# A change to a kernel

A Trainium2 kernel in raw Bass. Each change is traced through the code before it is run; then its result is given, and at the end why.

## The inputs

From the reference program:

~~~python
D_MODEL = 1024
BATCH = 1
SEQ = 512
DEPTH = 2
GRID_W = 64
CTX_LEN = 256
NA_HEAD_DIM = 64
NA_HEADS = (D_MODEL // 2) // NA_HEAD_DIM
NA_WIDTH = NA_HEADS * NA_HEAD_DIM
NA_WIN_H = 8
NA_WIN_W = 16
NA_QBLK_W = 16
NA_KBLK_W = 32
RET_HEAD_DIM = 128
RET_HEADS = (D_MODEL // 2) // RET_HEAD_DIM
RET_WIDTH = RET_HEADS * RET_HEAD_DIM
RET_CHUNK = 128
MIX_WIDTH = NA_WIDTH + RET_WIDTH
IN_COLS = 3 * NA_WIDTH + 5 * RET_WIDTH
ROPE_BASE = 10000.0
N_EXPERTS = 32
N_GROUPS = 8
EXPERTS_PER_GROUP = N_EXPERTS // N_GROUPS
TOP_K = 2
D_FF_EXPERT = D_MODEL // 2
MOE_BLOCK = 128
NORM_EPS = 1e-6
NEG_INF = -1e30
kernel_name = 'hybrid_na_retention_moe_dit'
_drawn_inputs = setup_inputs
def setup_inputs(seed: int = 0) -> dict:
    key = jax.random.key(seed)
    ks = jax.random.split(key, 20)
    f32 = jnp.float32
    nrm = lambda k, shape, s: jax.random.normal(k, shape, f32) * s
    base_decay = np.log(-np.log(1.0 - 2.0 ** (-5.0 - np.arange(RET_HEADS)))).astype(np.float32)
    return {
        'x': nrm(ks[0], (BATCH, SEQ, D_MODEL), 1.0),
        'c': nrm(ks[1], (BATCH, D_MODEL), 1.0),
        'ctx': nrm(ks[2], (BATCH, CTX_LEN, D_MODEL), 1.0),
        'c_ctx': nrm(ks[3], (D_MODEL,), 1.0),
        'ada_w': nrm(ks[4], (DEPTH, D_MODEL, 6 * D_MODEL), 0.5 * D_MODEL ** -0.5),
        'ada_b': nrm(ks[5], (DEPTH, 6 * D_MODEL), 0.02),
        'norm_mix_w': 1.0 + nrm(ks[6], (DEPTH, D_MODEL), 0.02),
        'norm_ffn_w': 1.0 + nrm(ks[7], (DEPTH, D_MODEL), 0.02),
        'w_in': nrm(ks[8], (DEPTH, D_MODEL, IN_COLS), D_MODEL ** -0.5),
        'na_q_norm': 1.0 + nrm(ks[9], (DEPTH, NA_HEAD_DIM), 0.02),
        'na_k_norm': 1.0 + nrm(ks[10], (DEPTH, NA_HEAD_DIM), 0.02),
        'na_rpb': nrm(ks[11], (DEPTH, NA_HEADS, 2 * NA_WIN_H - 1, 2 * NA_WIN_W - 1), 0.02),
        'ret_decay': jnp.asarray(base_decay)[None, None, :] + nrm(ks[12], (DEPTH, 2, RET_HEADS), 0.05),
        'w_out': nrm(ks[13], (DEPTH, MIX_WIDTH, D_MODEL), MIX_WIDTH ** -0.5),
        'router_w': nrm(ks[14], (D_MODEL, N_EXPERTS), D_MODEL ** -0.5),
        'router_bias': nrm(ks[15], (N_EXPERTS,), 0.01),
        'exp_w_gate': nrm(ks[16], (DEPTH, N_EXPERTS, D_MODEL, D_FF_EXPERT), D_MODEL ** -0.5),
        'exp_w_up': nrm(ks[17], (DEPTH, N_EXPERTS, D_MODEL, D_FF_EXPERT), D_MODEL ** -0.5),
        'exp_w_down': nrm(ks[18], (DEPTH, N_EXPERTS, D_FF_EXPERT, D_MODEL), D_FF_EXPERT ** -0.5),
    }
def setup_inputs(seed=0):
    import zlib
    import numpy as np
    out = dict(_drawn_inputs(seed))
    spreads = {}
    factors = {'na_q_norm': 8.0, 'na_k_norm': 8.0, 'na_rpb': 21.483}
    for name, (base, spread) in spreads.items():
        noise = np.random.default_rng([zlib.crc32(name.encode()), seed]).standard_normal(out[name].shape)
        drawn = base * np.exp(spread * noise) if base else spread * noise
        out[name] = __import__('jax').numpy.asarray(drawn.astype(out[name].dtype))
    for name, factor in factors.items():
        out[name] = (out[name] * factor).astype(out[name].dtype)
    return out
~~~

## The kernel

This version passes the check below. Parts that the changes do not touch are left out, as marked.

~~~python
from contextlib import ExitStack
import math
import numpy as np
import concourse.bass as bass
from concourse import mybir
F32 = mybir.dt.float32
F32R = mybir.dt.float32r
I32 = mybir.dt.int32
ACT = mybir.ActivationFunctionType
ALU = mybir.AluOpType
AX = mybir.AxisListType
P = 128
DEPTH, D, SEQ, CTX = 2, 1024, 512, 256
ROWS, COLS = 8, 64
KD = D // P
LAT = SEQ // P
NT = (SEQ + CTX) // P
TOK = SEQ + CTX
NAH, NAD = 8, 64
RH, RD = 4, 128
# ... lines 21 to 30 left out
EPS = 1e-6
RET_EPS = 1e-5
K = 256
W_SLOTS = [0, 16 * K]
TURN_AT = 7
QA, KA, VA = 32 * K, 44 * K, 56 * K
QB, KB, VB, GF, GB = 74 * K, 86 * K, 98 * K, 110 * K, 122 * K
# ... lines 38 to 52 left out
def build(nc, A):
    stack = ExitStack()
    with stack:
        def sb(name, shape, dt=F32):
            return stack.enter_context(nc.sbuf_tensor(name, shape, dt))
        def sem(name):
            return stack.enter_context(nc.semaphore(name))
        def dram(name, shape, dt=F32):
            return nc.dram_tensor(name, shape, dt).ap()
        X = sb("X", [P, NT, D])
        hT = sb("hT", [P, KD, TOK])
# ... lines 64 to 66 left out
        bc = [sb(f"bc{i}", [P, D]) for i in range(4)]
# ... lines 68 to 77 left out
        PS = [stack.enter_context(nc.psum_tensor(f"PS{i}", [P, 512], F32)) for i in range(8)]
# ... lines 79 to 82 left out
        neghalf = cut(32)
        ss = cut(8)
        msq = cut(8)
        rstd = cut(8)
        lnscale = cut(1)
        decay = cut(DEPTH * 2 * RH)
# ... lines 89 to 100 left out
        wgt = cut(2 * NT)
# ... lines 102 to 107 left out
        def area(off, shape):
            n = int(np.prod(shape))
            names = "abc"[:len(shape)]
            v = arena[:, off:off + n]
            if len(shape) > 1:
                pat = f"p ({' '.join(names)}) -> p {' '.join(names)}"
                v = v.rearrange(pat, **{names[i]: shape[i] for i in range(len(shape))})
            return v
# ... lines 116 to 123 left out
        normw = area(QB, (D,))
        hrow1 = [area(QB + (1 + i) * D, (D,)) for i in range(2)]
        junk = [area(QB + (3 + i) * D, (D,)) for i in range(2)]
# ... lines 127 to 141 left out
        dec = [area(12 * K + i * 512, (512,)) for i in range(4)]
        Wd = [area(32 * K + i * D, (2, SEQ)) for i in range(3)]
        mix_gate = [area(44 * K + i * D, (D,)) for i in range(2)]
        wo0 = area(56 * K, (KD, CH))
        dctx = bc[3][:, 0:1024].rearrange("p (a b c) -> p a b c", a=2, b=2)
        ofb = [bc[2][:, 0:512], bc[2][:, 512:1024]]
        mixT = area(QB, (4, TOK))
        hT2 = area(16 * K, (KD, TOK))
        wo1 = area(0, (KD, CH))
        otmp = [area(52 * K + i * 512, (512,)) for i in range(2)]
        wg = [area(s * 48 * K, (KD, FF)) for s in range(2)]
        wu = [area(s * 48 * K + 16 * K, (KD, FF)) for s in range(2)]
        wd = [area(s * 48 * K + 32 * K, (4, D)) for s in range(2)]
        hrow2 = [area(98 * K + t * D, (D,)) for t in range(NT)]
        normw2 = area(122 * K, (D,))
        junk2 = [area(126 * K, (D,)), area(130 * K, (D,))]
        xg = [area(96 * K + s * D, (D,)) for s in range(2)]
        yb = area(104 * K, (D,))
        th = area(108 * K, (FF,))
        act = area(110 * K, (FF,))
# ... lines 162 to 167 left out
        x_hi = split("x_hi", arena_at + 4 * 112 * K, [KD, P])
        x_lo = split("x_lo", arena_at + 4 * 116 * K, [KD, P])
        a_hi = split("a_hi", arena_at + 4 * 120 * K, [4, P])
# ... lines 171 to 179 stand in the diff
        second = tabs[:, 64:64 + NBLK]
        y_idx = tabs[:, 128:129].bitcast(I32)
        y_place = tabs[:, 192:192 + NBLK + 1].bitcast(I32)
        r_at = [0]
        def rt(shape):
            n = int(np.prod(shape))
            i, o = divmod(r_at[0], D)
            if o + n > D:
                i, o = i + 1, 0
            r_at[0] = i * D + o + n
            v = bc[i][:, o:o + n]
# ... lines 191 to 195 left out
        route_t = {n: rt(shape) for n, shape in dict(
            score=(NT, NE), ssel=(NT, NE), pairs=(NT * NG, 6), gsum=(NT, NG), gmax=(NT,), gcand=(NT, NG),
            gfirst=(NT,), ing=(NT, NG), pen=(NT, NG), ms=(NT, NE), top=(NT,), cand=(NT, NE), M=(NT, NE),
            before=(NT + 1, NE), extra=(NE,), zero=(NE,), ovinc=(NE,), ovb=(NE,), count=(NE,), ovcmp=(NOV, NE),
            ovexp=(NOV,), npair=(1,), oh=(2 * NT, NE), tmp=(2 * NT, NE), first=(2 * NT,), s=(2 * NT,),
            rank=(2 * NT,), full=(2 * NT,), q=(2 * NT,), r=(2 * NT,), pos=(2 * NT,), ov=(2 * NT,), e=(2 * NT,),
            blk=(2 * NT,), qcmp=(2 * NT, NT - 1)).items()}
        route_t["in_blk"] = area(128 * K, (2 * NT, NBLK))
        in_row = area(122 * K, (2 * NT, P))
        row_no, blk_no = tabs[:, 256:256 + P], tabs[:, 256 + P:256 + P + NBLK]
        mod_d = [dram(f"mod_d{l}", (3, P, CH)) for l in range(DEPTH)]
        h_d = dram("h_d", (TOK, D))
        y_d = dram("y_d", (2 * TOK, D))
        cc_in = sem("cc_in")
        const_in = sem("const_in")
        x_in = sem("x_in")
# ... lines 212 to 217 stand in the diff
        act_step = sem("act_step")
        pool_step = sem("pool_step")
        pe_step = sem("pe_step")
        N_CONST = 12
        NAMES = """ada_in0 ada_in1 ada_done rows_in mod_rows mod_out
# ... lines 223 to 229 stand in the diff
        wg_in0 wg_in1 wu_in0 wu_in1 wd_in0 wd_in1 whi_ready wlo_ready w_used
# ... lines 231 to 243 stand in the diff
            def link(ins):
                ins.then_inc(s, 1)
                steps[which] += 1
                eng.wait_ge(s, steps[which])
            return link
        def meet(eng, who):
            meetings[who] = meetings.get(who, 0) + 1
            eng.drain().then_inc(met, 1)
            eng.wait_ge(met, 5 * meetings[who])
        def tiles(l):
            return NT if l < DEPTH - 1 else LAT
        KIND = ["norm", "norm", "v", "rope", "rope", "v", "gate", "gate"]
        def proj_units(l):
            full = [1, 2, 4, 5]
            return [(c, t) for c in range(8) for t in range(NT if l < DEPTH - 1 or c in full else LAT)]
# ... lines 259 to 264 left out
        def ada_pieces(l):
            own = [(l, r, k) for r in range(0 if l == 0 else 1, 3) for k in range(KD)]
            return own + ([(l + 1, 0, k) for k in range(KD)] if l < DEPTH - 1 else [])
# ... lines 268 to 311 left out
        def _(sp):
# ... lines 313 to 320 left out
            def store_rows(l, q):
                ll, r, _ = ada_pieces(l)[q * KD]
# ... lines 323 to 327 left out
            sp.dma_start(cc, A["cc"]).then_inc(cc_in, 16)
            sp.dma_start(rows[:, 0, :], A["ada_b"][0]).then_inc(S(0, "rows_in"), 16)
            for t in range(NT):
# ... lines 331 to 333 left out
                sp.dma_start(X[:, t, :], src).then_inc(x_in, 16)
            for p in range(NT, ada_start(0)):
                piece(0, p)
            const(ident[:, :], A["ident"])
            const(upper[:, :], A["upper"])
            const(decay, A["ret_decay"].rearrange("a b c -> (a b c)").partition_broadcast(P))
            const(rw[:, :, :], A["router_w"].rearrange("(k p) n -> p k n", p=P))
            const(rbias, A["router_bias"].partition_broadcast(P))
            const(rev8, A["rev8"].partition_broadcast(P))
            const(rev32, A["rev32"].partition_broadcast(P))
            const(ovidx, A["ovidx"].partition_broadcast(P))
            const(ints[:, 0:NE], A["first_blocks"].partition_broadcast(P))
            const(less_none, A["assign_ids"])
            for n, name in enumerate(("na_q_norm", "na_k_norm")):
                const(nag[:, 2 * n:2 * n + 2, :].rearrange("p a b -> p (a b)"),
                      A[name].rearrange("a b -> (a b)").partition_broadcast(P))
            for l in range(DEPTH):
                w_in = A["w_in"][l].rearrange("(k p) n -> p k n", p=P)
                def load_win(c):
                    sp.dma_start(win[c % 2], w_in[:, :, c * CH:(c + 1) * CH]).then_inc(S(l, f"win{c % 2}"), 16)
                if l == 0:
                    store_rows(0, 0)
                    sp.wait_ge(S(l, "mod_out"), 16)
                    for n, (i, q) in enumerate(((0, 1), (0, 0), (1, 1), (1, 0))):
                        load_mod(0, bc[n][:, :], i, q).then_inc(S(l, "modb_in"), 16)
                    sp.dma_start(normw, A["norm_mix_w"][l].partition_broadcast(P)).then_inc(S(l, "modb_in"), 16)
                load_win(0)
                sp.dma_start(cosF, A["cos_t"]).then_inc(S(l, "tab_in"), 16)
# ... lines 362 to 367 stand in the diff
                load_win(1)
                units = proj_units(l)
# ... lines 370 to 376 left out
                for _, what, n in sorted(todo, key=lambda x: x[0]):
# ... lines 378 to 388 left out
                    if what == "bias_high":
                        sp.wait_ge(S(l, "trow_done"), sum(needs_row(u) for u in units))
                        sp.dma_start(mask, A["na_mask"]).then_inc(S(l, "mask_in"), 16)
                        for h in (5, 6):
                            sp.dma_start(bias[h], A["rpb"][l][h]).then_inc(S(l, "bias_in0"), 16)
                    if what == "bias_low":
                        sp.wait_ge(S(l, "proj_done"), last[6])
                        for h in range(5):
                            sp.dma_start(bias[h], A["rpb"][l][h]).then_inc(S(l, "bias_in1"), 16)
                    if what == "bias_top":
                        sp.wait_ge(S(l, "proj_done"), last[7])
                        sp.dma_start(bias[7], A["rpb"][l][7]).then_inc(S(l, "bias_in2"), 16)
                        sp.dma_start(delta[0], A["delta"][0]).then_inc(S(l, "delta_in"), 16)
# ... lines 402 to 404 left out
                sp.dma_start(delta[1], A["delta"][1]).then_inc(S(l, "delta_in2"), 16)
                sp.dma_start(dctx, A["delta_ctx"]).then_inc(S(l, "delta_in2"), 16)
# ... lines 407 to 412 left out
                sp.wait_ge(S(l, "w_mult"), 2 * len(ret_steps(l)))
                sp.dma_start(wo1, wo[:, :, CH:D]).then_inc(S(l, "wo_in1"), 16)
                sp.wait_ge(S(l, "ret_norm"), len(ret_groups(l)))
                for n, (i, q) in enumerate(((0, 4), (0, 3), (1, 4), (1, 3))):
                    load_mod(l, bc[n][:, :], i, q).then_inc(S(l, "g_in"), 16)
                sp.dma_start(normw2, A["norm_ffn_w"][l].partition_broadcast(P)).then_inc(S(l, "g_in"), 16)
# ... lines 419 to 421 left out
                def expert_up(s, e):
                    sp.dma_start(wu[s], A["exp_w_up"][l, e].rearrange("(k p) n -> p k n", p=P))\
                        .then_inc(S(l, f"wu_in{s}"), 16)
                def expert_down(s, e):
                    sp.dma_start(wd[s], A["exp_w_down"][l, e].rearrange("(k p) n -> p k n", p=P))\
                        .then_inc(S(l, f"wd_in{s}"), 16)
                for t in range(tiles(l)):
                    sp.wait_ge(S(l, "g_row"), t + 1)
                    sp.dma_start(h_d[t * P:(t + 1) * P, :], hrow2[t]).then_inc(S(l, "h_out"), 16)
                sp.wait_ge(S(l, "logit_done"), tiles(l))
# ... lines 432 to 435 left out
                sp.wait_ge(S(l, "h_out"), 16 * tiles(l))
                meet(sp, "sp")
# ... lines 438 to 448 left out
                for i in range(2):
                    load_mod(l, ffn_gate[i], i, 5).then_inc(S(l, "gb_in"), 16)
                if l < DEPTH - 1:
# ... lines 452 to 473 stand in the diff
            link(pool.memset(ones[:, :], 1.0))
# ... lines 475 to 483 stand in the diff
                        b = n % 2
                        n += 1
                        pool.wait_ge(S(l, "qk_ms_ready"), n)
                        pool.tensor_tensor(qk_rs[:, b * NAH:(b + 1) * NAH], qk_ms[:, b * NAH:(b + 1) * NAH],
                                           neghalf[:, 0:NAH], ALU.pow).then_inc(S(l, "qk_rs_ready"), 1)
# ... lines 489 to 495 left out
                meet(pool, "pool")
# ... lines 497 to 508 left out
                meet(pool, "pool")
                for g in range(len(ret_groups(l))):
                    pool.wait_ge(S(l, "hvar_ready"), g + 1)
                    pool.tensor_tensor(hrstd, hvar, neghalf[:, 0:8], ALU.pow).then_inc(S(l, "hrstd_ready"), 1)
# ... lines 513 to 516 left out
                pool.wait_ge(S(l, "logit_done"), tiles(l))
                pool.wait_ge(S(l, "h_out"), 16 * tiles(l))
# ... lines 519 to 530 left out
                meet(pool, "pool")
                n_pairs = pool.value_load(ints[0:1, 79:80], min_val=NE // 2, max_val=NBLK // 2 - 1)
                def store(b):
# ... lines 534 to 537 left out
                    pool.indirect_dma_start(y_d, bass.IndirectOffsetOnAxis(ap=y_idx, axis=0), yb, None,
                                            bounds_check=2 * TOK - 1, oob_is_err=False)\
                        .then_inc(S(l, "y_out"), 16)
                    pool.wait_ge(S(l, "y_out"), 16 * b + 16)
# ... lines 542 to 547 left out
                        gather(s, bass.ds(b + 2, 1), i + 2)
                        store(b)
                store(2 * n_pairs)
# ... lines 551 to 557 stand in the diff
                    pool.drain()
        @block.tensor
        def _(pe):
            for l in range(DEPTH):
# ... lines 562 to 577 left out
                def rows_to_T(t, row, banks, done, evac):
                    for half in range(2):
                        u = 2 * t + half
                        if u >= len(banks):
                            pe.wait_ge(evac, u - len(banks) + 1)
                        for i in range(4):
                            c = (half * 4 + i) * P
# ... lines 585 to 587 left out
                def turn_h(t):
                    pe.wait_ge(S(l, "hrow_ready"), t + 1)
# ... lines 590 to 607 left out
                for n, (c, t) in enumerate(units):
# ... lines 609 to 611 left out
                    if c == 0:
                        pe.wait_ge(S(l, "hT_ready"), 2 * t + 2)
                    elif n == n_c0:
                        pe.wait_ge(S(l, "hT_ready"), 2 * NT)
# ... lines 616 to 635 left out
                def scores(n):
                    hp, j, e, ranges, _, _ = nu[n]
# ... lines 638 to 658 left out
                def values(n):
                    hp, j, _, _, tiles_, _ = nu[n]
# ... lines 661 to 680 left out
                def ret_scores(m):
                    g, a, r, qts, kt, _ = steps_r[m]
                    w = len(qts) * P
                    if m >= 2:
                        pe.wait_ge(S(l, "w_mult"), 2 * (m - 1))
                    pe.matmul(PS[m % 2][:, 0:w], kbT[:, r, kt * P:(kt + 1) * P],
                              qbT[:, r, qts[0] * P:qts[0] * P + w], start=True, stop=True)\
                        .then_inc(S(l, "st_done"), 1)
                ret_scores(0)
                for m, (g, a, r, qts, kt, end) in enumerate(steps_r):
                    if m + 1 < len(steps_r):
                        ret_scores(m + 1)
                    pe.wait_ge(S(l, "w_mult"), 2 * m + 2)
                    if a == 0 and g >= 3:
                        pe.wait_ge(S(l, "ret_norm"), g - 2)
# ... lines 696 to 700 left out
                    mm.then_inc(S(l, "w_used_r"), 1)
                nt = tiles(l)
# ... lines 703 to 716 left out
                pe.wait_ge(S(l, "w_mult"), 2 * len(steps_r))
                pe.wait_ge(S(l, "ret_norm"), len(ret_groups(l)) - 2)
# ... lines 719 to 721 left out
                pe.wait_ge(S(l, "ret_norm"), len(ret_groups(l)))
# ... lines 723 to 728 left out
                for c in range(2):
                    if c == 1:
                        pe.wait_ge(S(l, "wo_in1"), 16)
                    for t in range(nt):
# ... lines 733 to 737 left out
                        project_out(c, t, range(4 if n < LAT else 0, KD)).then_inc(S(l, "op_done"), 1)
# ... lines 739 to 760 left out
                def unit(b, u, hi, lo, banks, start, stop):
# ... lines 762 to 765 left out
                    for i, (x, w) in enumerate(products):
# ... lines 767 to 770 left out
                        for k in range(2):
                            one = banks[0] is banks[1]
# ... lines 773 to 776 left out
                pe.wait_ge(S(l, "xg_in0"), 16)
# ... lines 778 to 780 left out
                with pe.Fori(0, n_pairs) as i:
                    for s in range(2):
# ... lines 783 to 797 left out
                        turn_x(o, 1).then_inc(S(l, f"xg_used{o}"), 1)
                        pe.wait_ge(S(l, "ahi_ready"), b + 1)
                        pe.wait_ge(S(l, "y_copied"), 2 * b + 2)
# ... lines 801 to 807 stand in the diff
        @block.scalar
        def _(act_e):
            link = chain(act_e, "act", act_step)
            act_e.wait_ge(cc_in, 16)
            act_e.activation(cth, cc, ACT.Tanh, scale=0.5).then_inc(sc_tanh, 1)
# ... lines 813 to 824 stand in the diff
                        act_e.wait_ge(S(l, "tr_done"), u + 1)
                        act_e.activation(hT[:, 4 * half:4 * half + 4, t * P:(t + 1) * P],
                                         PS[6 + half][:, :].rearrange("p (a b) -> p a b", a=4), ACT.Copy)\
                            .then_inc(S(l, "hT_ready"), 1)
                units = proj_units(l)
                n_row = counted(units, needs_row)
                n_norm = counted(units, lambda u: KIND[u[0]] == "norm")
                def evac_row(n):
                    if n < 0 or not needs_row(units[n]):
                        return
                    c, t = units[n]
                    m = n_row[n] - 1
                    dst = {0: qaT, 1: kaT, 3: qbT, 4: kbT}[c]
                    act_e.wait_ge(S(l, "trow_done"), m + 1)
                    act_e.activation(dst[:, :, t * P:(t + 1) * P],
                                     PS[4 + m % 2][:, :].rearrange("p (a b) -> p a b", a=4), ACT.Copy)\
                        .then_inc(S(l, "trow_evac"), 1)
                evac_h(0)
                evac_h(1)
                for n in range(len(units) + 2):
                    if n < len(units):
                        c, t = units[n]
                        kind = KIND[c]
                        if kind == "gate" and KIND[units[n - 1][0]] != "gate":
                            act_e.wait_ge(S(l, "ada_done"), len(ada_pieces(l)))
# ... lines 850 to 852 left out
                        if kind == "norm":
# ... lines 854 to 856 left out
                            act_e.activation(sqbuf[m % 2], PS[n % 4][:, :], ACT.Square).then_inc(S(l, "act_rel"), 1)
                        elif kind == "v":
                            act_e.activation({2: va, 5: vb}[c][:, t, :], PS[n % 4][:, :], ACT.Copy)\
                                .then_inc(S(l, "act_rel"), 1)
                        elif kind == "gate":
                            act_e.activation({6: gf, 7: gb}[c][:, t, :], PS[n % 4][:, :], ACT.Tanh, scale=0.5)\
                                .then_inc(S(l, "act_rel"), 1)
                    evac_row(n - 2)
                    if n + 2 < NT:
                        evac_h(n + 2)
                meet(act_e, "act_e")
                nu = na_units(l)
                def evac_p(n):
                    w = len(nu[n][4])
                    act_e.wait_ge(S(l, "pt_done"), n + 1)
                    if n >= 2:
                        act_e.wait_ge(S(l, "pv_done"), n // 2)
                    act_e.activation(pT[n % 2][:, 0:w, :],
                                     PS[3 + n % 2][:, 0:w * P].rearrange("p (a b) -> p a b", a=w), ACT.Copy)\
                        .then_inc(S(l, "pt_evac"), 1)
                for n in range(len(nu) + 6):
                    if 2 <= n < len(nu) + 2:
                        evac_p(n - 2)
                    if n < len(nu):
                        hp, j, e, ranges, _, _ = nu[n]
                        w = sum(k for _, k in ranges)
# ... lines 883 to 885 left out
                        act_e.activation(pexp[n % 2][:, 0:w], PS[S_BANKS[n % 4]][:, 0:w], ACT.Exp,
                                         bias=negmax[:, n % 4:n % 4 + 1], accum_out=rsum[:, n:n + 1])\
                            .then_inc(S(l, "p_ready"), 1)
                    for o, (hp, t0, w, last_unit) in enumerate(na_outputs(l)):
                        if n == last_unit + 5:
                            act_e.wait_ge(S(l, "pv_done"), (last_unit + 1) // 2)
                            act_e.activation(mixT_na[:, hp, t0 * P:(t0 + w) * P], PS[5 + o % 2][:, 0:w * P], ACT.Copy)\
# ... lines 893 to 899 stand in the diff
                        act_e.wait_ge(S(l, "delta_in2"), 32)
                    for d in range(2):
                        if m >= 2:
                            act_e.wait_ge(S(l, "w_mult"), 2 * m + d - 3)
                        src = delta[a // 3][:, a % 3, d, :] if qts[0] == 0 else dctx[:, d, a, :]
                        lg = decay[:, (l * 2 + d) * RH + r:(l * 2 + d) * RH + r + 1]
                        act_e.activation(dec[(2 * m + d) % 4][:, 0:w], src, ACT.Exp, bias=lnscale, scale=lg)\
                            .then_inc(S(l, "dec_ready"), 1)
                nt = tiles(l)
                for t in range(nt):
                    act_e.wait_ge(S(l, "mt_done"), t + 1)
                    act_e.activation(mixT[:, :, t * P:(t + 1) * P],
                                     PS[2 + t % 4][:, :].rearrange("p (a b) -> p a b", a=4), ACT.Copy)\
                        .then_inc(S(l, "mt_evac"), 1)
                for n in range(nt + 2):
                    if n >= 2:
                        t = n - 2
                        for half in range(2):
                            act_e.wait_ge(S(l, "g_tr"), 2 * t + half + 1)
                            act_e.activation(hT2[:, 4 * half:4 * half + 4, t * P:(t + 1) * P],
                                             PS[2 + half][:, :].rearrange("p (a b) -> p a b", a=4), ACT.Copy)\
                                .then_inc(S(l, "g_hT"), 1)
                    if n < nt:
                        act_e.wait_ge(S(l, "x_upd"), nt + n + 1)
                        if n >= 2:
                            act_e.wait_ge(S(l, "g_ss"), n - 1)
                        act_e.activation(junk2[n % 2], X[:, n, :], ACT.Square, accum_out=ss[:, n:n + 1])\
                            .then_inc(S(l, "g_ss"), 1)
                act_e.wait_ge(S(l, "logit_done"), nt)
# ... lines 929 to 947 left out
                with act_e.Fori(0, n_pairs) as i:
                    for s in range(2):
                        o = 1 - s
                        b = 2 * i + s
                        def high(u):
# ... lines 953 to 955 left out
                            act_e.activation(w_hi[u % 3][:, :, :], raw(s, u), ACT.Copy).then_inc(S(l, "whi_ready"), 1)
# ... lines 957 to 962 left out
                        act_e.activation(th, PS[2][:, :], ACT.Tanh, scale=0.5).then_inc(S(l, "th_ready"), 1)
# ... lines 964 to 968 left out
                        act_e.activation(a_hi[:, :, :], PS[4][:, :].rearrange("p (a b) -> p a b", a=4), ACT.Copy)\
# ... lines 970 to 972 left out
                        high(10)
                        high(11)
# ... lines 975 to 991 stand in the diff
            def route(l):
                T = tiles(l)
                v = {}
                for n, a in route_t.items():
                    per = {NT: T, NT + 1: T + 1, 2 * NT: 2 * T, NT * NG: T * NG}.get(a.shape[1], a.shape[1])
# ... lines 997 to 999 left out
                def ts(out, a, x, op, y=None, op2=None):
                    link(dve.tensor_scalar(out, a, x, y, op, op2) if op2 is not None
                         else dve.tensor_scalar(out, a, x, None, op))
                def red(out, a, op):
                    link(dve.tensor_reduce(out, a, AX.X, op))
# ... lines 1005 to 1042 left out
                    i = dve.tensor_tensor(v["before"][:, t + 1, :], v["before"][:, t, :], v["M"][:, t, :], ALU.add)
# ... lines 1044 to 1079 left out
                numbers = less_none.rearrange("p (k t) -> p k t", k=2)[:, :, 0:T].unsqueeze(3)\
                    .broadcast_to([P, 2, T, NBLK])
                tt(kte(v["in_blk"]), kte(v["in_blk"]), numbers, ALU.mult)
# ... lines 1083 to 1105 left out
                .then_inc(sc_ready, 1)
            dve.wait_ge(S(0, "rows_in"), 16)
            dve.wait_ge(S(0, "ada_done"), KD)
# ... lines 1109 to 1135 stand in the diff
                def row_free(n):
                    m = n_row[n] - 1
                    if m >= 2:
                        dve.wait_ge(S(l, "trow_done"), m - 1)
                    return rowbuf[m % 2]
                def norm_front(n):
# ... lines 1142 to 1144 left out
                    link(dve.tensor_reduce(qk_ss[:, o], sqbuf[b].rearrange("p (h d) -> p h d", h=NAH), AX.X, ALU.add))
                    dve.tensor_scalar(qk_ms[:, o], qk_ss[:, o], 1.0 / NAD, EPS, ALU.mult, ALU.add)\
# ... lines 1147 to 1157 left out
                def rope(n):
# ... lines 1159 to 1161 left out
                    if t >= LAT:
# ... lines 1163 to 1235 left out
                def head_norm(g, part):
# ... lines 1237 to 1239 left out
                    if part == 0:
                        dve.wait_ge(S(l, "w_used_r"), ret_end(l, g))
                    if part == 2:
                        dve.wait_ge(S(l, "hrstd_ready"), g + 1)
# ... lines 1244 to 1257 left out
                    if part == 1:
                        dve.tensor_scalar(hvar, mv.rearrange("p (a b) -> p a b", b=2)[:, :, 1], RET_EPS, 4.0,
                                          ALU.add, ALU.mult).then_inc(S(l, "hvar_ready"), 1)
# ... lines 1261 to 1264 left out
                    if part == 3:
                        dve.tensor_tensor(mix[:, qts[0]:qts[0] + n, r * RD:(r + 1) * RD],
                                          ofb[0][:, 0:n * P].rearrange("p (a b) -> p a b", a=n),
                                          ofb[1][:, 0:n * P].rearrange("p (a b) -> p a b", a=n), ALU.add)\
                            .then_inc(S(l, "ret_norm"), 1)
                link(dve.memset(mv, 0.0))
                for m, (g, a, r, qts, kt, _) in enumerate(ret_steps(l)):
                    w = len(qts) * P
                    for d in range(2):
                        dve.wait_ge(S(l, "st_done"), m + 1)
                        dve.wait_ge(S(l, "dec_ready"), 2 * m + d + 1)
                        if m >= 3:
                            dve.wait_ge(S(l, "w_used_r"), m - 2)
                        dve.tensor_tensor(Wd[m % 3][:, d, 0:w], PS[m % 2][:, 0:w], dec[(2 * m + d) % 4][:, 0:w],
                                          ALU.mult).then_inc(S(l, "w_mult"), 1)
# ... lines 1280 to 1289 left out
                nt = tiles(l)
# ... lines 1291 to 1294 left out
                def ffn_row(t):
# ... lines 1296 to 1299 left out
                    dve.tensor_tensor(hrow2[t], hrow2[t], bc[b][:, :], ALU.add).then_inc(S(l, "g_row"), 1)
# ... lines 1301 to 1319 left out
                def low_x(half):
                    o = slice(4 * half, 4 * half + 4)
                    low(x_lo[:, o, :], PS[half][:, :].rearrange("p (a b) -> p a b", a=4), x_hi[:, o, :], "xlo_ready")
                for half in range(2):
                    dve.wait_ge(S(l, "xhi_ready"), half + 1)
                    low_x(half)
                with dve.Fori(0, n_pairs) as i:
                    for s in range(2):
# ... lines 1328 to 1346 left out
                        dve.wait_ge(S(l, "xhi_ready"), 2 * b + 4)
                        low_x(1)
# ... lines 1349 to 1365 stand in the diff
    col, row = tok // ROWS, tok % ROWS
    time = row * COLS + col
    freqs = 10000.0 ** (-np.arange(32, dtype=np.float64) / 32)
    ang = np.stack([row[:, None] * freqs, col[:, None] * freqs], axis=1)
    cos = np.repeat(np.cos(ang)[:, :, None, :], 2, axis=2).reshape(LAT, P, RD)
    sin = np.sin(ang).reshape(LAT, P, 64)
# ... lines 1372 to 1377 left out
    delta = np.stack([fwd, bwd]).reshape(2, NT, P, SEQ).transpose(2, 0, 1, 3)
# ... lines 1379 to 1386 left out
    return {
# ... lines 1388 to 1392 left out
        "assign_ids": (np.arange(2 * NT)[None] * P + np.arange(P)[:, None] - NO_ROW).astype(f),
# ... lines 1394 to 1424 left out
~~~

## The check

Each version is built for the chip and then run in the instruction-level simulator with its race detector on. The run must end, and the outputs must be finite and agree with the reference within bounds. A version can fail by a data race, a semaphore race, a deadlock, NaN or inf, wrong values, a read of memory that it has not written, or a refusal by the build. The simulator fills memory that was never written with NaN and refuses most reads of bytes that still belong to an earlier tile.

## Change 1, to the kernel above

~~~diff
--- before.py
+++ after.py
@@ -171,9 +171,9 @@
         a_lo = split("a_lo", arena_at + 4 * 122 * K, [4, P])
         w_hi = [split(f"w_hi{i}", hT_at + 4 * i * D, [2, FF]) for i in range(3)]
         w_lo = [split(f"w_lo{i}", hT_at + 4 * (3 + i) * D, [2, FF]) for i in range(3)]
-        y1 = [area(2 * i * D, (D,)) for i in range(NT)]
-        y2 = [area((2 * i + 1) * D, (D,)) for i in range(NT)]
-        z = [area((2 * NT + i) * D, (D,)) for i in range(2)]
+        y_at = [QA + i * D for i in range(10)] + [94 * K, 98 * K]
+        y1 = [area(y_at[2 * i], (D,)) for i in range(NT)]
+        y2 = [area(y_at[2 * i + 1], (D,)) for i in range(NT)]
         ffn_gate = [area(124 * K + i * D, (D,)) for i in range(2)]
         assign = ints[:, 80:80 + NBLK]
         token = tabs[:, 0:NBLK].bitcast(I32)
@@ -212,6 +212,7 @@
         pool_passed = sem("pool_passed")
         out_done = sem("out_done")
         sc_tanh = sem("sc_tanh")
+        lg_ready = sem("lg_ready")
         sc_ready = sem("sc_ready")
         decay_exp = sem("decay_exp")
         dve_step = sem("dve_step")
@@ -223,7 +224,7 @@
         modb_in next_in ss_done ms_ready rstd_ready hrow_ready tr_done hT_ready
         win0 win1 proj_done act_rel gate_rel qk_ms_ready qk_rs_ready row_ready trow_done trow_evac
         vshift tab_in delta_in2 mask_in bias_in0 bias_in1 bias_in2 bias_ready s_done nm_ready qz_first qz_more p_ready diag_ready pt_done pt_evac pv_done o_evac
-        delta_in lg_ready st_done dec_ready w_mult w_used_r pvr_done hvar_ready hrstd_ready ret_norm
+        delta_in st_done dec_ready w_mult w_used_r pvr_done hvar_ready hrstd_ready ret_norm
         wo_in0 wo_in1 gate_in mt_done mt_evac op_done x_upd
         g_in g_ss g_ms g_rs g_row g_tr g_hT h_out logit_done exp_done m_ready rank_done route_ready
         numbers_in places_ready places_done token_ready
@@ -231,13 +232,14 @@
         idx_cp0 idx_cp1 y_idx_cp xg_in0 xg_in1 xg_used0 xg_used1 xt_done xhi_ready xlo_ready
         th_ready gate_step a_ready at_done ahi_ready alo_ready y_copied yb_free y_out
         gb_in y_in0 y_in1 y_in2 y_in3 y_in4 y_in5 z_first comb_done""".split()
-        POOL_DMA = ("xg_in0", "xg_in1", "y_out")
-        SEMS = {(None, n): sem(n) for n in NAMES if n not in POOL_DMA}
-        SEMS.update({(l, n): sem(f"{n}_{l}") for l in range(DEPTH) for n in POOL_DMA})
+        KEPT = ("xg_in0", "xg_in1", "y_out", "gb_in", "next_in", "y_in0", "y_in1", "y_in2", "y_in3", "y_in4",
+                "y_in5", "z_first", "comb_done")
+        SEMS = {(None, n): sem(n) for n in NAMES if n not in KEPT}
+        SEMS.update({(l, n): sem(f"{n}_{l}") for l in range(DEPTH) for n in KEPT})
         met = sem("met")
         cleared = sem("cleared")
         def S(l, name):
-            return SEMS[l if name in POOL_DMA else None, name]
+            return SEMS[l if name in KEPT else None, name]
         steps = {"dve": 0, "act": 0, "pool": 0, "pe": 0}
         meetings = {}
         def chain(eng, which, s):
@@ -362,6 +364,8 @@
                 sp.dma_start(sinF, A["sin_t"]).then_inc(S(l, "tab_in"), 16)
                 n_parts = len(ada_pieces(l)) // KD
                 q0 = ada_start(l) // KD
+                if l:
+                    sp.wait_ge(S(l - 1, "comb_done"), tiles(l - 1))
                 first = 3 * l + (0 if l == 0 else 1) + q0
                 sp.dma_start(rows[:, q0:n_parts, :], A["ada_b"][first:first + n_parts - q0]
                              .rearrange("q p x -> p q x")).then_inc(S(l, "rows_in"), 16)
@@ -452,22 +456,19 @@
                     for n, (i, q) in enumerate(((0, 1), (0, 0), (1, 1), (1, 0))):
                         load_mod(l + 1, bc[n][:, :], i, q).then_inc(S(l, "next_in"), 16)
                 meet(sp, "sp")
+                if l < DEPTH - 1:
+                    numbers = [s_.num for (k_, _), s_ in SEMS.items() if k_ is None]
+                    sp.sem_clear(range(min(numbers), max(numbers) + 1)).then_inc(cleared, 1)
+                    sp.dma_start(normw, A["norm_mix_w"][l + 1].partition_broadcast(P)).then_inc(S(l, "next_in"), 16)
                 for t in range(tiles(l)):
                     for k, buf in ((0, y1), (1, y2)):
                         sp.dma_start(buf[t], y_d[k * TOK + t * P:k * TOK + (t + 1) * P, :])\
                             .then_inc(S(l, f"y_in{t}"), 16)
-                if l < DEPTH - 1:
-                    sp.dma_start(normw, A["norm_mix_w"][l + 1].partition_broadcast(P)).then_inc(S(l, "next_in"), 16)
-                    sp.wait_ge(S(l, "next_in"), 80)
                 if l == DEPTH - 1:
                     for t in range(LAT):
                         sp.wait_ge(S(l, "comb_done"), t + 1)
                         sp.dma_start(A["out"][t * P:(t + 1) * P, :], X[:, t, :]).then_inc(out_done, 16)
                     sp.wait_ge(out_done, 16 * LAT)
-                meet(sp, "sp")
-                if l < DEPTH - 1:
-                    numbers = [s_.num for (k_, _), s_ in SEMS.items() if k_ is None]
-                    sp.sem_clear(range(min(numbers), max(numbers) + 1)).then_inc(cleared, 1)
         @block.gpsimd
         def _(pool):
             link = chain(pool, "pool", pool_step)
@@ -475,9 +476,10 @@
             link(pool.memset(neghalf, -0.5))
             link(pool.memset(lnscale, math.log(RD ** -0.5)))
             for l in range(DEPTH):
-                pool.wait_ge(S(l, "ms_ready"), 1)
-                pool.tensor_tensor(rstd[:, 0:NT], msq[:, 0:NT], neghalf[:, 0:NT], ALU.pow)\
-                    .then_inc(S(l, "rstd_ready"), 1)
+                for t in range(NT):
+                    pool.wait_ge(S(l, "ms_ready"), t + 1)
+                    pool.tensor_tensor(rstd[:, t:t + 1], msq[:, t:t + 1], neghalf[:, 0:1], ALU.pow)\
+                        .then_inc(S(l, "rstd_ready"), 1)
                 n = 0
                 for u in proj_units(l):
                     if KIND[u[0]] == "norm":
@@ -551,7 +553,6 @@
                 for s in range(2):
                     pool.wait_ge(S(l, f"xg_in{s}"), 16 * n_pairs + 16)
                 pool.sem_inc(pool_passed, 1)
-                meet(pool, "pool")
                 meet(pool, "pool")
                 if l < DEPTH - 1:
                     pool.wait_ge(cleared, 1)
@@ -801,7 +802,6 @@
                         for f in range(4):
                             unit(b, 8 + f, [a_hi[:, f, :]] * 2, [a_lo[:, f, :]] * 2, [PS[5], PS[6]], f == 0, f == 3)
                 meet(pe, "pe")
-                meet(pe, "pe")
                 if l < DEPTH - 1:
                     pe.wait_ge(cleared, 1)
                     pe.drain()
@@ -813,12 +813,15 @@
             act_e.wait_ge(const_in, 16 * N_CONST)
             act_e.activation(decay, decay, ACT.Exp).then_inc(decay_exp, 1)
             act_e.wait_ge(x_in, 16 * NT)
+            def squares(l, t):
+                if t >= 2:
+                    act_e.wait_ge(S(l, "ss_done"), t - 1)
+                act_e.activation(junk[t % 2], X[:, t, :], ACT.Square, accum_out=ss[:, t:t + 1])\
+                    .then_inc(S(l, "ss_done"), 1)
             for l in range(DEPTH):
-                for t in range(NT):
-                    if t >= 2:
-                        act_e.wait_ge(S(l, "ss_done"), t - 1)
-                    act_e.activation(junk[t % 2], X[:, t, :], ACT.Square, accum_out=ss[:, t:t + 1])\
-                        .then_inc(S(l, "ss_done"), 1)
+                if l == 0:
+                    for t in range(NT):
+                        squares(0, t)
                 def evac_h(t):
                     for half in range(2):
                         u = 2 * t + half
@@ -893,7 +896,7 @@
                                 .then_inc(S(l, "o_evac"), 1)
                 meet(act_e, "act_e")
                 act_e.wait_ge(S(l, "delta_in"), 16)
-                act_e.wait_ge(S(l, "lg_ready"), 1)
+                act_e.wait_ge(lg_ready, 1)
                 for m, (g, a, r, qts, _, _) in enumerate(ret_steps(l)):
                     w = len(qts) * P
                     if m == 3:
@@ -975,17 +978,17 @@
                 act_e.wait_ge(S(l, "w_used"), 2 * n_pairs * UNITS + 3)
                 evac_y(2 * n_pairs)
                 meet(act_e, "act_e")
-                act_e.wait_ge(S(l, "y_in0"), 32)
-                for t in range(nt):
-                    act_e.wait_ge(S(l, f"y_in{t}"), 32)
-                    if t >= 2:
-                        act_e.wait_ge(S(l, "comb_done"), t - 1)
-                    act_e.activation(z[t % 2], y1[t], ACT.Copy, scale=wgt[:, 2 * t:2 * t + 1])\
-                        .then_inc(S(l, "z_first"), 1)
-                meet(act_e, "act_e")
                 if l < DEPTH - 1:
                     act_e.wait_ge(cleared, 1)
                     act_e.drain()
+                for t in range(nt + 1):
+                    if t < nt:
+                        act_e.wait_ge(S(l, f"y_in{t}"), 32)
+                        act_e.activation(y1[t], y1[t], ACT.Copy, scale=wgt[:, 2 * t:2 * t + 1])\
+                            .then_inc(S(l, "z_first"), 1)
+                    if t >= 1 and l < DEPTH - 1:
+                        act_e.wait_ge(S(l, "comb_done"), t)
+                        squares(l + 1, t - 1)
         @block.vector
         def _(dve):
             link = chain(dve, "dve", dve_step)
@@ -1109,27 +1112,32 @@
             dve.tensor_tensor(rows[:, 0, :], PS[6][:, :], rows[:, 0, :], ALU.add).then_inc(S(0, "mod_rows"), 1)
             dve.wait_ge(const_in, 16 * N_CONST)
             dve.wait_ge(decay_exp, 1)
-            dve.tensor_scalar(decay, decay, -1.0, None, ALU.mult).then_inc(S(0, "lg_ready"), 1)
+            dve.tensor_scalar(decay, decay, -1.0, None, ALU.mult).then_inc(lg_ready, 1)
             link(dve.tensor_scalar(nag[:, 0:2, :], nag[:, 0:2, :], NAD ** -0.5, None, ALU.mult))
+            def scale_norm_weight():
+                for n in (0, 2):
+                    link(dve.scalar_tensor_tensor(bc[n][:, :], bc[n][:, :], 1.0, normw, ALU.add, ALU.mult))
+            def mean_square(l, t):
+                dve.wait_ge(S(l, "ss_done"), t + 1)
+                dve.tensor_scalar(msq[:, t:t + 1], ss[:, t:t + 1], 1.0 / D, EPS, ALU.mult, ALU.add)\
+                    .then_inc(S(l, "ms_ready"), 1)
+            def mixer_row(l, t):
+                a, b = (0, 1) if t < LAT else (2, 3)
+                dve.wait_ge(S(l, "rstd_ready"), t + 1)
+                if t >= 2:
+                    dve.wait_ge(S(l, "tr_done"), 2 * (t - 1))
+                link(dve.scalar_tensor_tensor(hrow1[t % 2], X[:, t, :], rstd[:, t:t + 1], bc[a][:, :],
+                                              ALU.mult, ALU.mult))
+                dve.tensor_tensor(hrow1[t % 2], hrow1[t % 2], bc[b][:, :], ALU.add)\
+                    .then_inc(S(l, "hrow_ready"), 1)
             for l in range(DEPTH):
-                if l:
-                    dve.memset(msq[:, :], 1.0).then_inc(S(l, "lg_ready"), 1)
                 if l == 0:
                     dve.wait_ge(S(l, "modb_in"), 80)
-                for n in (0, 2):
-                    link(dve.scalar_tensor_tensor(bc[n][:, :], bc[n][:, :], 1.0, normw, ALU.add, ALU.mult))
-                dve.wait_ge(S(l, "ss_done"), NT)
-                dve.tensor_scalar(msq[:, 0:NT], ss[:, 0:NT], 1.0 / D, EPS, ALU.mult, ALU.add)\
-                    .then_inc(S(l, "ms_ready"), 1)
-                dve.wait_ge(S(l, "rstd_ready"), 1)
-                for t in range(NT):
-                    a, b = (0, 1) if t < LAT else (2, 3)
-                    if t >= 2:
-                        dve.wait_ge(S(l, "tr_done"), 2 * (t - 1))
-                    link(dve.scalar_tensor_tensor(hrow1[t % 2], X[:, t, :], rstd[:, t:t + 1], bc[a][:, :],
-                                                  ALU.mult, ALU.mult))
-                    dve.tensor_tensor(hrow1[t % 2], hrow1[t % 2], bc[b][:, :], ALU.add)\
-                        .then_inc(S(l, "hrow_ready"), 1)
+                    scale_norm_weight()
+                    for t in range(NT):
+                        mean_square(l, t)
+                    for t in range(NT):
+                        mixer_row(l, t)
                 units = proj_units(l)
                 n_act, n_row = counted(units, act_reads), counted(units, needs_row)
                 n_norm = counted(units, lambda u: KIND[u[0]] == "norm")
@@ -1349,17 +1357,24 @@
                         low_w(10)
                         low_w(11)
                 meet(dve, "dve")
+                if l < DEPTH - 1:
+                    dve.wait_ge(cleared, 1)
+                    dve.drain()
+                    dve.wait_ge(S(l, "next_in"), 80)
+                    scale_norm_weight()
                 dve.wait_ge(S(l, "gb_in"), 32)
                 for t in range(nt):
-                    v = z[t % 2]
+                    v = y1[t]
                     dve.wait_ge(S(l, "z_first"), t + 1)
                     link(dve.scalar_tensor_tensor(v, y2[t], wgt[:, 2 * t + 1:2 * t + 2], v, ALU.mult, ALU.add))
                     link(dve.tensor_tensor(v, v, ffn_gate[0 if t < LAT else 1], ALU.mult))
                     dve.tensor_tensor(X[:, t, :], X[:, t, :], v, ALU.add).then_inc(S(l, "comb_done"), 1)
-                meet(dve, "dve")
+                    if l < DEPTH - 1:
+                        if t >= 1:
+                            mixer_row(l + 1, t - 1)
+                        mean_square(l + 1, t)
                 if l < DEPTH - 1:
-                    dve.wait_ge(cleared, 1)
-                    dve.drain()
+                    mixer_row(l + 1, nt - 1)
 def _constants():
     f = np.float32
     tok = np.arange(SEQ)
~~~

### Trace

1. Hunks in order.
- `y1`, `y2` move to `y_at`; `z` goes away.
- `lg_ready` becomes its own semaphore and leaves `NAMES`.
- `POOL_DMA` becomes `KEPT`, adding `gb_in`, `next_in`, `y_in*`, `z_first`, `comb_done` per layer.
- SP: a `comb_done` wait before the `rows` load when `l > 0`; the clear and the `normw` load move to just after the layer's last meeting; the second meeting and the wait on `next_in` go.
- Pool: `rstd` per tile; one meeting fewer. PE: one meeting fewer.
- Scalar: `squares` helper; `z` is computed in `y1` after `cleared`; next-layer squares interleaved.
- Vector: helpers `scale_norm_weight`, `mean_square`, `mixer_row`; next-layer rows interleaved with the combine; the `msq` memset goes.

2. Space. D = 1024 floats is 4K with K = 256. `QA + i * D` for i = 0..9 covers 32K to 72K; the other two rows take 94K–98K and 98K–102K. `normw` is 74K–78K, `hrow1` 78K–86K, `junk` 86K–94K, `ffn_gate` 124K–132K, `W_SLOTS` 0–32K. Does any of these meet a `y` row? None does. The places of `cosF`, `sinF` and `rows` are left out. The `rows` load waits for `comb_done`; the table loads precede that wait, and nothing printed settles their place.

3. Do the expert buffers clash with the new loads? `wg`, `wu`, `wd` reach 96K, `yb` is at 104K. The `y_in` and `normw` loads follow `meet(sp, "sp")`, which waits for all five engines' drains. Every `store` also waits on `y_out` before Pool reaches that meeting, so `y_d` is complete. Closed.

4. Meetings. Each engine lost exactly one `meet` per layer, so `5 * meetings[who]` still agrees across SP, Pool, PE, Scalar and Vector.

5. Clear. `sp.sem_clear(...)` comes after the meeting, and Pool, PE, Scalar and Vector each have `wait_ge(cleared, 1)` before touching shared semaphores. Increments that may straddle the clear are `gb_in`, `next_in`, `y_in*`, `z_first` and `comb_done`, all in `KEPT`. SP clears before it issues `load_win` for layer 1. `KEPT` is created after the plain names, and `lg_ready` before them; the min-to-max range of the plain names stays free of both if numbers are handed out in order. Is `lg_ready` still satisfied in layer 1? It is incremented once and never cleared, so the wait for 1 holds.

6. Uninitialised or stale data. Vector waits `next_in` at 80, which is five loads of 16: four `bc` and one `normw`. `scale_norm_weight` then uses them. `y1[t]` is scaled in place by Scalar after `y_in{t}` reaches 32, and Vector waits `z_first` at t + 1 before reading it. X tile t is squared only after `comb_done` reaches t + 1. These orders are sound.

7. Small statistics. Layer 0: six squares, six `mean_square`, six Pool powers, then six rows. `ms_ready` and `rstd_ready` count to 6, and `mixer_row(0, t)` waits for t + 1. Scalar finishes its six squares and goes on to `evac_h(0)`, so rows can be turned and released. Layer 0 closes.

8. The interleaved tail at l = 0 has nt = 6. Vector runs, for each t: combine t (`comb_done` = t + 1), `mixer_row(1, t - 1)` when t >= 1, then `mean_square(1, t)`. Scalar runs, for each t to 6: scale `y1[t]`, then wait `comb_done` >= t and `squares(1, t - 1)`. First trips: Vector combines 0, and `mean_square(1, 0)` waits `ss_done` 1. Scalar at t = 1 scales `y1[1]`, sees `comb_done` 1 and squares tile 0. Pool turns `ms_ready` 1 into `rstd_ready` 1. Vector at t = 1 combines 1 and makes row 0. No cycle so far.

9. Does the row-buffer wait inside `mixer_row` fit the new place? It says `if t >= 2: dve.wait_ge(S(l, "tr_done"), 2 * (t - 1))`. For row 2, met at Vector's t = 3, the need is `tr_done` >= 2. PE, past `cleared`, turns row 0 as u = 0 and 1; those need only `hrow_ready` 1. Scalar reads every half from `PS[6 + half]`, so the transposes alternate over two banks. The value 2 is reached. Row 2 closes.

10. Row 3 is met at Vector's t = 4, after `comb_done` = 5. It needs `tr_done` >= 4, so PE must turn row 1, u = 2 and 3. The PE code is `if u >= len(banks): pe.wait_ge(evac, u - len(banks) + 1)`. With two banks, u = 2 waits for an evacuation count of 1. The evacuation of PS[6] is done in Scalar's `evac_h(0)`, which increments `hT_ready`. The call to `rows_to_T` is left out, but the banks it fills must be the two that `evac_h` reads.

11. When does Scalar reach `evac_h(0)`? It stands in the next trip of `for l`, after the whole tail loop. At t = 5 Scalar waits `comb_done` >= 5, which holds, and squares tile 4. At t = nt = 6 it waits `comb_done` >= 6 for `squares(1, 5)`. `comb_done` 6 comes from Vector's combine of t = 5, which sits after `mixer_row(1, 3)` in Vector's program order.

12. The cycle: Vector at `mixer_row(1, 3)` waits for `tr_done` 4; PE waits for `hT_ready` 1 before u = 2; Scalar waits for `comb_done` 6 before `evac_h(0)`; Vector would give that only after the row. Could another engine raise any of the three? `tr_done` is raised by PE, `hT_ready` by Scalar's evacuation alone, `comb_done` by Vector alone. The clear has zeroed `hT_ready` and `tr_done`, so no old count from layer 0 helps. The Trainium skill's page on debugging hangs names an unsatisfiable set of semaphore waits as a usual cause, and this is one.

13. Remaining place: final layer. Scalar and Vector skip the next-layer parts; SP waits `comb_done` per tile and `out_done` 64. Nothing new there.

14. Weighing: the space and clear changes mostly close; the hidden position of the rope tables stays a minor doubt. The three-engine cycle arises on every schedule, at the end of layer 0, before any output is stored. The forecast is that the run stops in a deadlock.

Verdict before the run: it deadlocks (chance of passing: 4 in 100).

### Result

The version deadlocked.

~~~text
DeadlockException: Deadlock detected!
simulate(): machine quiescent with 39 timeline(s) still parked — deadlock:
  core 0 I-3395: parked on SemWait { wait: SyncWait { sync_type: semaphore, id: 125, ant_name: Some("hT_ready"), wait_mode: sem_ge_imm, wait_value: Some(1), wait_reg: None }, receive_overhead_ns: 29 }
  core 0 I-347: parked on SemWait { wait: SyncWait { sync_type: semaphore, id: 224, ant_name: Some("comb_done_0"), wait_mode: sem_ge_imm, wait_value: Some(6), wait_reg: None }, receive_overhead_ns: 0 }
  core 0 I-6102: parked on SemWait { wait: SyncWait { sync_type: semaphore, id: 224, ant_name: Some("comb_done_0"), wait_mode: sem_ge_imm, wait_value: Some(6), wait_reg: None }, receive_overhead_ns: 4 }
  core 0 I-829: parked on SemWait { wait: SyncWait { sync_type: semaphore, id: 121, ant_name: Some("ms_ready"), wait_mode: sem_ge_imm, wait_value: Some(5), wait_reg: None }, receive_overhead_ns: 35 }
[cut]
~~~

## Trying a fix

Step 12 found it: `hT_ready` 1 is PE's wait at u = 2, `comb_done_0` 6 includes Scalar's, and `ms_ready` 5 is Pool behind `mixer_row(1, 3)`. The list is cut. Repair: finish all combines and mean squares before the first row needing an evacuation, row 3.

~~~diff
--- before.py
+++ after.py
@@ -1371,9 +1371,10 @@
                     dve.tensor_tensor(X[:, t, :], X[:, t, :], v, ALU.add).then_inc(S(l, "comb_done"), 1)
                     if l < DEPTH - 1:
-                        if t >= 1:
+                        if 1 <= t <= 3:
                             mixer_row(l + 1, t - 1)
                         mean_square(l + 1, t)
                 if l < DEPTH - 1:
-                    mixer_row(l + 1, nt - 1)
+                    for t in range(3, nt):
+                        mixer_row(l + 1, t)
 def _constants():
     f = np.float32
~~~

Rows 0 to 2 need at most `tr_done` 2, reached before any evacuation. Vector then gives `comb_done` 6 and the last `ms_ready`, so Scalar can finish its squares and enter `evac_h(0)`; rows 3 to 5 follow as in layer 0. No count or space changes. The remaining risk is a fault in layer 1 that the deadlock hid, perhaps the unseen place of `rows`; it weighs little. Chance of passing: 86 in 100.

The patched version passed the check.

The run confirms that the ring is gone and that nothing it hid fails this check; the patched version was not run on a chip. The forecast's "the last `ms_ready`, so Scalar can finish its squares" is backwards: `mean_square(1, 5)` first waits for Scalar's sixth square. The patch cures the fault but gives up interleaving row 3 with the combines. Scalar's tail loop may be another place to mend, by making evacuations there.

## Why change 1 failed

An engine must not wait for work that depends, directly or through other engines' waits, on something which it does itself only after that wait. The rule comes from the order of the printed code. Before the change the rows were made in the next trip, after the last meeting, so every combine was done before Scalar reached the evacuations. The semaphores would stall a chip alike (not run).

The trace in hindsight. The forecast was right. Step 12 decided it, with steps 10 and 11 giving the numbers. Two steps are false in part. Step 8 says "for each t to 6: scale `y1[t]`"; `if t < nt` skips the scale at t = 6, and `if t >= 1` skips the wait at t = 0, so there are six scales and six waits for `comb_done`. Step 5 lists `y_in*`, `z_first` and `comb_done` among the increments that may straddle the clear, but SP issues the `y_in` loads after `sp.sem_clear`, and Scalar and Vector raise the other two only after `wait_ge(cleared, 1)`; only `gb_in` and the four `bc` loads counted in `next_in` are issued before the clear. The ring depends on neither.

Step 10 inferred two banks from `PS[6 + half]`, as the call to `rows_to_T` is left out; the printed wait for `hT_ready` fits that. Step 5 rested on semaphore numbers being handed out in order, and step 2 left the places of `cosF`, `sinF` and `rows` open. The patched version leaves all of these alone and passes, so none of them fails this check; the pass does not itself show the left-out lines.

To carry over. When work of the next layer is interleaved into a loop's tail, follow each new wait through the waits of the other engines, and check that the chain does not lead back to something which the waiting engine does only later. The evacuation that frees a PSUM bank is one link to look for.
